# Scheduling of the output-projection weight loads in the even layers: a per-load earliest issue point recorded in the attention loop

A Trainium2 kernel in raw Bass for eight cores, reviewed for correctness before it was run.

## The reference

~~~python
import jax, jax.numpy as jnp
from jax import lax
import numpy as np
D_MODEL = 2048
BATCH = 8
SEQ = 2048
DEPTH = 4
CHUNK = 64
QBLK = 128
EPS = 1e-6
A_HEADS = 8
A_NOPE = 128
A_ROPE = 64
A_VDIM = 128
A_QLORA = 512
A_KVLORA = 256
ROPE_THETA = 10000.0
B_HEADS = 8
B_HDIM = 128
B_PREV = 8
B_BAND = (B_PREV + 1) * CHUNK
REL_CLIP = 128
SG_WIDTH = D_MODEL
SG_GROUPS = 8
SG_LEN = 128
A_WIDTH = A_HEADS * A_VDIM
B_WIDTH = B_HEADS * B_HDIM
AB_WIDTH = A_WIDTH + B_WIDTH
AB_IN = A_QLORA + A_KVLORA + A_ROPE + 3 * B_WIDTH + AB_WIDTH
N_EVEN = (DEPTH + 1) // 2
N_ODD = DEPTH // 2
kernel_name = "hybrid_mla_bandattn_gmlp_sandwich_adaln"
def rmsnorm(x, g):
    xf = x.astype(jnp.float32)
    y = xf * lax.rsqrt(jnp.mean(xf * xf, axis=-1, keepdims=True) + EPS)
    return y.astype(x.dtype) * g
def layernorm(x, g, b):
    xf = x.astype(jnp.float32)
    mu = jnp.mean(xf, axis=-1, keepdims=True)
    var = jnp.mean(jnp.square(xf - mu), axis=-1, keepdims=True)
    return ((xf - mu) * lax.rsqrt(var + EPS)).astype(x.dtype) * g + b
def rope(x, pos):
    half = x.shape[-1] // 2
    freqs = ROPE_THETA ** (-jnp.arange(half, dtype=jnp.float32) / half)
    ang = pos[:, None] * freqs[None, :]
    cos = jnp.cos(ang)[:, None, :].astype(x.dtype)
    sin = jnp.sin(ang)[:, None, :].astype(x.dtype)
    x1, x2 = x[..., :half], x[..., half:]
    return jnp.concatenate([x1 * cos - x2 * sin, x1 * sin + x2 * cos], axis=-1)
def chunk_causal_attention(q, k, v):
    bsz, s_len, h, dk = q.shape
    nb = s_len // QBLK
    scale = dk ** -0.5
    qb = q.reshape(bsz, nb, QBLK, h, dk).swapaxes(0, 1)
    kchunk = jnp.arange(s_len) // CHUNK
    def one(args):
        qi, i = args
        s = jnp.einsum('bqhd,bkhd->bhqk', qi, k, preferred_element_type=jnp.float32) * scale
        qchunk = (i * QBLK + jnp.arange(QBLK)) // CHUNK
        mask = kchunk[None, :] <= qchunk[:, None]
        p = jax.nn.softmax(jnp.where(mask, s, -jnp.inf), axis=-1)
        return jnp.einsum('bhqk,bkhd->bqhd', p.astype(v.dtype), v)
    o = lax.map(one, (qb, jnp.arange(nb)))
    return o.swapaxes(0, 1).reshape(bsz, s_len, h, v.shape[-1])
def chunk_band_attention(q, k, v, rel_table):
    bsz, s_len, h, d = q.shape
    nc = s_len // CHUNK
    scale = d ** -0.5
    pad = ((0, 0), (B_PREV * CHUNK, 0), (0, 0), (0, 0))
    kp = jnp.pad(k, pad)
    vp = jnp.pad(v, pad)
    rel = (B_PREV * CHUNK + jnp.arange(CHUNK))[:, None] - jnp.arange(B_BAND)[None, :]
    bias = rel_table[:, jnp.clip(rel, -REL_CLIP, REL_CLIP) + REL_CLIP].astype(jnp.float32)
    def one(i):
        qi = lax.dynamic_slice_in_dim(q, i * CHUNK, CHUNK, axis=1)
        kb = lax.dynamic_slice_in_dim(kp, i * CHUNK, B_BAND, axis=1)
        vb = lax.dynamic_slice_in_dim(vp, i * CHUNK, B_BAND, axis=1)
        s = jnp.einsum('bqhd,bkhd->bhqk', qi, kb, preferred_element_type=jnp.float32) * scale + bias[None]
        valid = (i - B_PREV) * CHUNK + jnp.arange(B_BAND) >= 0
        p = jax.nn.softmax(jnp.where(valid[None, None, None, :], s, -jnp.inf), axis=-1)
        return jnp.einsum('bhqk,bkhd->bqhd', p.astype(vb.dtype), vb)
    o = lax.map(one, jnp.arange(nc))
    return o.swapaxes(0, 1).reshape(bsz, s_len, h, d)
def mla_band_mixer(h, w_in, g_q, w_uq, g_kv, w_ukv, rel_table, w_out, pos):
    bsz, s_len, _ = h.shape
    z = h @ w_in
    o1 = A_QLORA
    o2 = o1 + A_KVLORA
    o3 = o2 + A_ROPE
    o4 = o3 + B_WIDTH
    o5 = o4 + B_WIDTH
    o6 = o5 + B_WIDTH
    cq, ckv, kr, bq, bk, bv, gate = jnp.split(z, [o1, o2, o3, o4, o5, o6], axis=-1)
    q = (rmsnorm(cq, g_q) @ w_uq).reshape(bsz, s_len, A_HEADS, A_NOPE + A_ROPE)
    q = jnp.concatenate([q[..., :A_NOPE], rope(q[..., A_NOPE:], pos)], axis=-1)
    kv = (rmsnorm(ckv, g_kv) @ w_ukv).reshape(bsz, s_len, A_HEADS, A_NOPE + A_VDIM)
    kr = rope(kr[:, :, None, :], pos)
    k = jnp.concatenate([kv[..., :A_NOPE], jnp.broadcast_to(kr, (bsz, s_len, A_HEADS, A_ROPE))], axis=-1)
    oa = chunk_causal_attention(q, k, kv[..., A_NOPE:]).reshape(bsz, s_len, A_WIDTH)
    shp = (bsz, s_len, B_HEADS, B_HDIM)
    ob = chunk_band_attention(bq.reshape(shp), bk.reshape(shp), bv.reshape(shp), rel_table)
    ob = ob.reshape(bsz, s_len, B_WIDTH)
    y = jnp.concatenate([oa, ob], axis=-1) * jax.nn.silu(gate)
    return y @ w_out
def spatial_gating_mixer(h, w_in, ln_g, ln_b, w_s, b_s, w_out):
    bsz, s_len, _ = h.shape
    u, v, gate = jnp.split(h @ w_in, 3, axis=-1)
    v = layernorm(v, ln_g, ln_b)
    n = s_len // SG_LEN
    dg = SG_WIDTH // SG_GROUPS
    v = v.reshape(bsz, n, SG_LEN, SG_GROUPS, dg)
    cpos = jnp.arange(SG_LEN) // CHUNK
    mask = cpos[None, :] <= cpos[:, None]
    ws = jnp.where(mask[None], w_s, jnp.zeros((), w_s.dtype))
    sv = jnp.einsum('gij,bnjgd->bnigd', ws, v) + b_s.T[:, :, None]
    y = u * sv.reshape(bsz, s_len, SG_WIDTH) * jax.nn.silu(gate)
    return y @ w_out
def setup_inputs(seed: int = 0) -> dict:
    key = jax.random.key(seed)
    ks = jax.random.split(key, 20)
    f32 = jnp.float32
    nrm = lambda k, shp, s: jax.random.normal(k, shp, f32) * s
    return {
        "x": nrm(ks[0], (BATCH, SEQ, D_MODEL), 1.0),
        "c": nrm(ks[1], (BATCH, D_MODEL), 1.0),
        "w_mod": nrm(ks[2], (DEPTH, D_MODEL, 3 * D_MODEL), 0.5 * D_MODEL ** -0.5),
        "b_mod": nrm(ks[3], (DEPTH, 3 * D_MODEL), 0.01),
        "g_pre": 1.0 + nrm(ks[4], (DEPTH, D_MODEL), 0.05),
        "g_post": 1.0 + nrm(ks[5], (DEPTH, D_MODEL), 0.05),
        "ab_w_in": nrm(ks[6], (N_EVEN, D_MODEL, AB_IN), D_MODEL ** -0.5),
        "a_g_q": 1.0 + nrm(ks[7], (N_EVEN, A_QLORA), 0.05),
        "a_w_uq": nrm(ks[8], (N_EVEN, A_QLORA, A_HEADS * (A_NOPE + A_ROPE)), A_QLORA ** -0.5),
        "a_g_kv": 1.0 + nrm(ks[9], (N_EVEN, A_KVLORA), 0.05),
        "a_w_ukv": nrm(ks[10], (N_EVEN, A_KVLORA, A_HEADS * (A_NOPE + A_VDIM)), A_KVLORA ** -0.5),
        "b_rel_bias": nrm(ks[11], (N_EVEN, B_HEADS, 2 * REL_CLIP + 1), 0.5),
        "ab_w_out": nrm(ks[12], (N_EVEN, AB_WIDTH, D_MODEL), AB_WIDTH ** -0.5),
        "sg_w_in": nrm(ks[13], (N_ODD, D_MODEL, 3 * SG_WIDTH), D_MODEL ** -0.5),
        "sg_ln_g": 1.0 + nrm(ks[14], (N_ODD, SG_WIDTH), 0.05),
        "sg_ln_b": nrm(ks[15], (N_ODD, SG_WIDTH), 0.01),
        "sg_w_s": nrm(ks[16], (N_ODD, SG_GROUPS, SG_LEN, SG_LEN), 0.5 * SG_LEN ** -0.5),
        "sg_b_s": 1.0 + nrm(ks[17], (N_ODD, SG_GROUPS, SG_LEN), 0.05),
        "sg_w_out": nrm(ks[18], (N_ODD, SG_WIDTH, D_MODEL), SG_WIDTH ** -0.5),
    }
def reference(x, c, w_mod, b_mod, g_pre, g_post, ab_w_in, a_g_q, a_w_uq, a_g_kv, a_w_ukv,
              b_rel_bias, ab_w_out, sg_w_in, sg_ln_g, sg_ln_b, sg_w_s, sg_b_s, sg_w_out):
    pos = jnp.arange(x.shape[1], dtype=jnp.float32)
    cs = jax.nn.silu(c)
    for l in range(DEPTH):
        mod = cs @ w_mod[l] + b_mod[l]
        shift, scale, gate = jnp.split(mod[:, None, :], 3, axis=-1)
        h = rmsnorm(x, g_pre[l]) * (1 + scale) + shift
        i = l // 2
        if l % 2 == 0:
            y = mla_band_mixer(h, ab_w_in[i], a_g_q[i], a_w_uq[i], a_g_kv[i], a_w_ukv[i],
                               b_rel_bias[i], ab_w_out[i], pos)
        else:
            y = spatial_gating_mixer(h, sg_w_in[i], sg_ln_g[i], sg_ln_b[i], sg_w_s[i],
                                     sg_b_s[i], sg_w_out[i])
        x = x + gate * rmsnorm(y, g_post[l])
    return x
~~~

## The kernel before

This version passed the check below.

Parts that the change does not touch are left out, as marked.

~~~python
import numpy as np
from contextlib import ExitStack
import concourse.bass as bass
import concourse.mybir as mybir
from concourse.bass_utils import run_bass_kernel_spmd
F32 = mybir.dt.float32
BF16 = mybir.dt.bfloat16
AF = mybir.ActivationFunctionType
ALU = mybir.AluOpType
AX = mybir.AxisListType
S = 2048
D = 2048
DEPTH = 4
EPS = 1e-6
NEG = -30000.0
CE = ("pe", "act", "dve", "pool")
class Tok:
    __slots__ = ("name", "w", "r", "closed", "pr", "psum", "at", "hold")
    ALL = []
    def __init__(self, name, psum=False):
        self.name = name
        self.psum = psum
# ... lines 23 to 35 left out
class Prog:
    NS = 8
    def __init__(self, nc, es):
        self.nc = nc
        self.hook = None
        self.sem = {e: es.enter_context(nc.semaphore("s_" + e)) for e in CE}
        self.cnt = {e: 0 for e in CE}
        self.dq = ("sp", "pool", "act")
        self.dsem = {q: [es.enter_context(nc.semaphore("d_%s%d" % (q, i))) for i in range(self.NS)] for q in self.dq}
# ... lines 45 to 57 left out
    def _publish(self, r, w, wp, key, val):
# ... lines 59 to 67 left out
        for t in wp:
# ... lines 69 to 73 left out
            else:
                if t.w.get(key, 0) < val:
                    t.w[key] = val
    def op(self, eng, fn, r=(), w=(), wp=(), sig=True, dma=False, wl=False):
        if not wl:
            self.nops += 1
# ... lines 80 to 85 left out
        if eng != "pe":
            xs = [t for t in (*r, *w, *wp) if t.psum]
            if xs:
# ... lines 89 to 91 left out
                for t in xs:
                    for d_ in (t.w, t.r, t.pr):
                        for k, v in d_.items():
                            if k != eng and waits.get(k, 0) < v:
                                waits[k] = v
                own = waits.get(eng)
# ... lines 98 to 117 left out
        elif xs:
            ownv = 0
            for t in r:
                ownv = max(ownv, t.w.get(eng, 0))
            for t in w:
                if not t.psum:
                    ownv = max(ownv, t.w.get(eng, 0), t.r.get(eng, 0))
            for t in wp:
                ownv = max(ownv, t.r.get(eng, 0))
                if not t.closed:
                    ownv = max(ownv, t.pr.get(eng, 0))
            if ownv:
                waits[eng] = ownv
            else:
                waits.pop(eng, None)
        if dma:
# ... lines 134 to 137 left out
            if self.dval[q][slot] > 0:
                waits[key] = max(waits.get(key, 0), self.dval[q][slot])
            self.dval[q][slot] += 16
            self._publish(r, w, wp, key, self.dval[q][slot])
            inc = (self.dsem[q][slot], 16)
        else:
# ... lines 144 to 153 left out
            else:
# ... lines 155 to 158 left out
                inc = None
        self.stream[eng].append((waits, fn, inc))
        if self.hook is not None and not wl and not self.pend["pe"][0]:
            self.hook()
    def emit(self, eng, e):
        seen = {}
        for waits, fn, inc in self.stream[eng]:
            for k, v in waits.items():
                if seen.get(k, 0) >= v:
                    continue
# ... lines 169 to 176 left out
def build(depth=DEPTH, stop=None):
    Tok.ALL = []
    nc = bass.Bass("TRN2", target_bir_lowering=False)
    def din(name, shape, dt=F32):
        return nc.dram_tensor(name, list(shape), dt, kind="ExternalInput").ap()
    def dscr(name, shape, dt):
        return nc.dram_tensor(name, list(shape), dt).ap()
# ... lines 184 to 206 left out
    out = nc.dram_tensor("out", [S, D], F32, kind="ExternalOutput").ap()
    XS = [dscr("XA", [S, D], F32), dscr("XB", [S, D], F32)]
    MROW = dscr("MROW", [12, D], F32)
    QN = dscr("QN", [8, 128, S], BF16)
    QR = dscr("QR", [4, 128, S], BF16)
    KN = dscr("KN", [8, 128, S], BF16)
    VA = dscr("VA", [S, 1024], BF16)
    BQ = dscr("BQ", [8, 128, S], BF16)
    BK = dscr("BK", [8, 128, S], BF16)
    BV = dscr("BV", [S, 1024], BF16)
    GT = dscr("GT", [S, D], BF16)
    UG = dscr("UG", [16, 128, S], BF16)
    VR = dscr("VR", [S, D], F32)
    es = ExitStack()
    with es:
        def sb(name, shape, dt):
            return es.enter_context(nc.sbuf_tensor(name, list(shape), dt))
        A = sb("A", [128, 16 * 2048], BF16)
        A3 = A[:].rearrange("p (k t) -> p k t", t=2048)
        AR = sb("AR", [128, 142 * 512], BF16)
        WB = [AR[:, 8192 * i:8192 * (i + 1)] for i in range(4)]
        SL = [AR[:, 32768 + 4096 * i:32768 + 4096 * (i + 1)] for i in range(8)]
        HB = [AR[:, 65536 + 2048 * i:65536 + 2048 * (i + 1)] for i in range(2)]
# ... lines 230 to 232 left out
        PS = es.enter_context(nc.psum_tensor("PS", [128, 4096], F32))
# ... lines 234 to 243 left out
        P = Prog(nc, es)
# ... lines 245 to 280 left out
            P.op("pe", lambda e: e.matmul(o, lhsT, rhs, start=start, stop=stop), r=r, w=w, sig=sig)
        def act(o, i, func, r, w=(), wp=(), bias=None, scale=None, accum=None):
            kw = {}
            if bias is not None:
                kw["bias"] = bias
            if scale is not None:
                kw["scale"] = scale
            if accum is not None:
                kw["accum_out"] = accum
            P.op("act", lambda e: e.activation(out=o, in_=i, func=func, **kw), r=r, w=w, wp=wp)
        def ts(eng, o, i, s1, s2, op0, op1, r, w=(), wp=()):
            if s2 is None:
                P.op(eng, lambda e: e.tensor_scalar(o, i, s1, None, op0), r=r, w=w, wp=wp)
            else:
                P.op(eng, lambda e: e.tensor_scalar(o, i, s1, s2, op0, op1), r=r, w=w, wp=wp)
        def stt(eng, o, i0, sc, i1, op0, op1, r, w=(), wp=()):
            P.op(eng, lambda e: e.scalar_tensor_tensor(o, i0, sc, i1, op0, op1), r=r, w=w, wp=wp)
        def tt(eng, o, i0, i1, op, r, w=(), wp=()):
            P.op(eng, lambda e: e.tensor_tensor(o, i0, i1, op), r=r, w=w, wp=wp)
        def cp(eng, o, i, r, w=(), wp=()):
            P.op(eng, lambda e: e.tensor_copy(o, i), r=r, w=w, wp=wp)
        def recip(o, i, r, w=(), wp=()):
            P.op("dve", lambda e: e.reciprocal(o, i), r=r, w=w, wp=wp)
        def mset(eng, o, val, w=(), wp=()):
            P.op(eng, lambda e: e.memset(o, val), w=w, wp=wp)
        def dma(q, o, i, r=(), w=(), wp=(), slow=False):
            if slow:
                P.op(q, lambda e: e.dma_start(out=o, in_=i, allow_slow_non_contiguous=True), r=r, w=w, wp=wp, dma=True)
            else:
                P.op(q, lambda e: e.dma_start(out=o, in_=i), r=r, w=w, wp=wp, dma=True)
        def chk(name):
            if stop == name:
                raise _Stop()
        rr = {"bank": 0, "fm": 0, "w": 0, "st": 0, "b6": 0, "mod": 0}
        def nb():
            b = rr["bank"] % 8
            rr["bank"] += 1
            return b
        def nfm():
            b = 4 * (rr["fm"] % 2)
            rr["fm"] += 1
            return b
        plan = {"bufs": [], "fns": [], "ready": [], "k": 0, "issued": 0}
        WBUF = {"W%d" % i: (WB[i], [WB_t[i]]) for i in range(4)}
        WBUF["V2"] = (AR[:, 32768:40960], [H_t[k] for k in range(0, 4)])
        WBUF["V3"] = (AR[:, 40960:49152], [H_t[k] for k in range(4, 8)])
        def wpump(force=-1):
            while plan["issued"] < len(plan["fns"]):
                j = plan["issued"]
                if j > force and P.nops < plan["ready"][j]:
                    return
                plan["issued"] += 1
                plan["fns"][j]()
        def wload_generic(buf, issue_fn, late=False):
            k = plan["k"]
            plan["k"] += 1
            if P.hook is None:
                plan["fns"].append(issue_fn)
                plan["ready"].append(P.nops if late else max(t.at for t in WBUF[buf][1]))
                issue_fn()
            elif plan["issued"] <= k:
                wpump(k)
        def ring():
            rr["w"] += 1
            return "W%d" % ((rr["w"] - 1) % 4)
        def wload(src, nkc, ncols, bufcols=None, col_off=0, buf=None, deps=()):
            bufcols = bufcols or ncols
            buf = buf or ring()
            ap, toks = WBUF[buf]
            view = ap[:, 0:nkc * bufcols].rearrange("p (k c) -> p k c", c=bufcols)
            def issue():
                P.op("pool", lambda e: e.dma_start(out=view[:, :, col_off:col_off + ncols], in_=src.rearrange("(k p) c -> p k c", p=128)),
                     r=deps, w=toks, dma=True, wl=True)
            wload_generic(buf, issue, len(deps) > 0)
            return view, toks
        def consts():
            dma("pool", identb[:], ident_d[:, :], w=[c_t])
            mset("dve", onesb[:], 1.0, wp=[c_t])
            mset("dve", onesf[:], 1.0, wp=[c_t])
            dma("sp", ccol_t, ccol[:, :], w=[grow_t])
            dma("sp", crep_t[:], crep[:, :], wp=[c_t])
            act(csT[:], ccol_t, AF.Silu, r=[grow_t], wp=[c_t])
            act(csF[:], ccol_t, AF.Silu, r=[grow_t], wp=[c_t])
        mod_seq = [(0, cg) for cg in (4, 5, 6, 7, 0, 1, 2, 3, 8, 9, 10, 11)] + [(l, cg) for l in (1, 2, 3) for cg in range(12)]
        def mod_pre(n):
            if n >= len(mod_seq):
                return
            l, cg = mod_seq[n]
            c0 = (cg % 4) * 512
            dma("sp", brow, b_mod[l:l + 1, cg * 512:(cg + 1) * 512], w=[brow_t])
            if cg // 4 == 1:
                dma("sp", grow, g_pre[l:l + 1, c0:c0 + 512], w=[grow_t])
            elif cg // 4 == 2:
                dma("sp", grow, g_post[l:l + 1, c0:c0 + 512], w=[grow_t])
        def mod_group(l, cg, b=None):
            n = rr["mod"]
            assert mod_seq[n] == (l, cg)
            rr["mod"] += 1
            if n == 0:
                mod_pre(0)
            wv, wt = wload(w_mod[l, :, cg * 512:(cg + 1) * 512], 16, 512)
            if b is None:
                b = nb()
            for kc in range(16):
                mm(bank(b)[0:1, :], csT[:, kc:kc + 1], wv[:, kc, :], kc == 0, kc == 15, r=wt + [c_t], w=[PS_t[b]], sig=(kc == 15))
            mod_fin(n, l, cg, b)
        def mod_fin(n, l, cg, b, inplace=False):
            kind = cg // 4
            c0 = (cg % 4) * 512
            o, ot = (brow, brow_t) if inplace else (row, row_t)
            tt("dve", o, bank(b)[0:1, :], brow, ALU.add, r=[PS_t[b], brow_t], w=[ot])
            if kind == 1:
                stt("dve", o, o, 1.0, grow, ALU.add, ALU.mult, r=[ot, grow_t], w=[ot])
            elif kind == 2:
                tt("dve", o, o, grow, ALU.mult, r=[ot, grow_t], w=[ot])
            m = l * 3 + kind
# ... lines 397 to 399 left out
        def fill():
            if fills:
                fills.pop(0)()
        def mod_dve(acc, acct, get_bank, buf, inplace, gap):
            n = rr["mod"]
            rr["mod"] += 1
            l, cg = mod_seq[n]
            wv, wt = wload(w_mod[l, :, cg * 512:(cg + 1) * 512], 16, 512, buf=buf)
            def part(q):
                for kc in range(4 * q, 4 * q + 4):
# ... lines 410 to 427 left out
        def tick():
            keep = []
            for n, fn in tail:
                if n <= 1:
                    fn()
                else:
                    keep.append((n - 1, fn))
            tail[:] = keep
        def b6():
# ... lines 437 to 444 left out
        def norm_stages(l_out, l_next, Xprev, Xnext):
            AR_, BR_ = 6, 7
# ... lines 447 to 470 left out
                h, ht = HB[t_ % 2], HB_t[t_ % 2]
                act(h, x, AF.Square, r=F_t(xs(t_)), w=s_ + [ht], accum=st[:, c + 7:c + 8])
                act(st[:, c + 8:c + 9], st[:, c + 7:c + 8], AF.Sqrt, r=s_, w=s_, bias=EPS, scale=1.0 / D)
                recip(st[:, c + 9:c + 10], st[:, c + 8:c + 9], r=s_, w=s_)
                stt("dve", y, x, st[:, c + 9:c + 10], Fs(AR_), ALU.mult, ALU.mult, r=F_t(xs(t_)) + F_t(AR_) + s_, w=F_t(ys(t_)))
                tt("pool", h, y, Fs(BR_), ALU.add, r=F_t(ys(t_)) + F_t(BR_), w=[ht])
                ht.hold += 1
            def s3(t_):
                h, ht = HB[t_ % 2], HB_t[t_ % 2]
                ht.hold -= 1
                for q in range(2):
                    b = 6 + q
                    tp = bank(b).bitcast(BF16)
                    for j in range(8):
                        fc = 8 * q + j
                        o, i_ = tp[:, j * 128:(j + 1) * 128], h[:, fc * 128:(fc + 1) * 128]
                        P.op("pe", lambda e, o=o, i_=i_: e.transpose(o, i_, identb[:]), r=[ht, c_t], w=[PS_t[b]], sig=(j == 7))
                    dst = A3[:, 8 * q:8 * q + 8, t_ * 128:(t_ + 1) * 128]
                    src = tp.rearrange("p (c t) -> p c t", t=128)
                    act(dst, src, AF.Copy, r=[PS_t[b]], w=[A_t[8 * q + j][t_] for j in range(8)])
            def hold2(t_):
                return F_t(xs(t_)) + F_t(ys(t_)) + F_t(AR_) + F_t(BR_)
            return load, newst, s1, s2, s3, cols, hold2
        def norm0():
            rep_load(6, 1)
            rep_load(7, 0)
            load, newst, s1, s2, s3, cols, hold2 = norm_stages(None, 0, x_in, None)
            load(0)
            load(1)
            def step(t_):
                if 2 <= t_ <= 17:
                    s3(t_ - 2)
                if t_ < 16:
                    newst(t_)
                    s2(t_)
                if t_ + 2 < 16:
                    load(t_ + 2)
            return step
        def out_norm(l, w_out_l, Xprev, Xnext, make_h, bufs):
            load, newst, s1, s2, s3, cols, hold2 = norm_stages(l, l + 1, Xprev, Xnext)
            ws = []
            for cg in range(4):
                ws.append(wload(w_out_l[:, cg * 512:(cg + 1) * 512], 16, 512, buf=bufs[cg]))
            rep_load(0, l * 3 + 2)
            load(0)
            def more():
                load(1)
                if make_h:
                    rep_load(6, l * 3 + 4)
                    rep_load(7, l * 3 + 3)
            if not tail:
                more()
                more = None
            units = [(t_, cg) for cg in range(4) for t_ in (0, 1)]
            units += [(t_, cg) for t_ in range(2, 14) for cg in range(4)]
            units += [(t_, cg) for cg in range(4) for t_ in (14, 15)]
            tasks = {}
            for u, (t_, cg) in enumerate(units):
                wv, wt = ws[cg]
                if cg == 0:
                    newst(t_)
                b = b6()
                for kc in range(16):
                    mm(bank(b), A3[:, kc, t_ * 128:(t_ + 1) * 128], wv[:, kc, :], kc == 0, kc == 15,
                       r=[A_t[kc][t_]] + wt, w=[PS_t[b]], sig=(kc == 15))
                si, c = cols[t_]
                j = 1 + t_ % 2
                tt("dve", Fs(j)[:, cg * 512:(cg + 1) * 512], bank(b), Fs(0)[:, cg * 512:(cg + 1) * 512], ALU.mult,
                   r=[PS_t[b]] + F_t(0), wp=F_t(j))
                act(bank(b), bank(b), AF.Square, r=[PS_t[b]], w=[st_t[si]] if cg == 0 else [], wp=[] if cg == 0 else [st_t[si]],
                    accum=st[:, c + cg:c + cg + 1])
                if cg == 3:
                    s1(t_)
                    if make_h:
                        tasks.setdefault(u + 1, []).append(later(hold2(t_), lambda t_=t_: s2(t_)))
                        tasks.setdefault(u + 6, []).append(lambda t_=t_: s3(t_))
                    if t_ + 2 < 16:
                        tasks.setdefault(u, []).append(lambda t_=t_: load(t_ + 2))
                tick()
                if more is not None and not tail:
                    more()
                    more = None
                for fn in tasks.pop(u, []):
                    fn()
            for u in sorted(tasks):
                for fn in tasks[u]:
                    tail.append((u - 63, fn))
        def fm_unit(wv, wt, cols, nkc, rhs_fn, b, tg, M=128):
            for kc in range(nkc):
                rhs, rt = rhs_fn(kc, tg)
                mm(bank(b)[0:M, :], wv[:, kc, cols], rhs, kc == 0, kc == nkc - 1, r=wt + rt, w=[PS_t[b]], sig=(kc == nkc - 1))
            tick()
        def fm_block(wv, wt, cols, nkc, rhs_fn, b0, M=128, banks=None):
            for kc in range(nkc):
                for tg in range(4):
                    rhs, rt = rhs_fn(kc, tg)
                    b = b0 + tg
                    mm(bank(b)[0:M, :], wv[:, kc, cols], rhs, kc == 0, kc == nkc - 1, r=wt + rt, w=[PS_t[b]], sig=(kc == nkc - 1))
        def rhs_A(kc, tg):
            return A3[:, kc, tg * 512:(tg + 1) * 512], Ag(kc, tg)
        def tm_tile(t_, rhs_fn, nkc, lhs_fn):
            b = nb()
            for kc in range(nkc):
                lhsT, lt = lhs_fn(kc, t_)
                rhs, rt = rhs_fn(kc)
                mm(bank(b), lhsT, rhs, kc == 0, kc == nkc - 1, r=lt + rt, w=[PS_t[b]], sig=(kc == nkc - 1))
            return b
        def lhs_A(kc, t_):
# ... lines 579 to 587 left out
        RT_t = [Tok("RT%d" % i) for i in range(4)]
        def rope_tm(src, srct, ngr, t_, ta, tb, dst, rtok, wtok):
            cs_ = H32(0)[:, t_ * 64:t_ * 64 + 64]
            c_b = cs_[:, 0:32].unsqueeze(1).to_broadcast([128, 2 * ngr, 32])
            s_b = cs_[:, 32:64].unsqueeze(1).to_broadcast([128, 2 * ngr, 32])
            v3 = src.rearrange("p (g c) -> p g c", c=32)
            tt("dve", ta.rearrange("p (g c) -> p g c", c=32), v3, c_b, ALU.mult, r=srct + [H_t[0]], w=[rtok])
            tt("dve", tb.rearrange("p (g c) -> p g c", c=32), v3, s_b, ALU.mult, r=srct + [H_t[0]], wp=[rtok])
# ... lines 596 to 598 left out
        def even_layer(i, mods, pre):
# ... lines 600 to 607 left out
            names = ["W%d" % ((rr["w"] + k) % 4) for k in range(4)]
            wv, wt = wload(w_in[:, 0:512], 16, 512, deps=F_t(6) + F_t(7) if pre is not None else ())
            bb_ = WBUF["W%d" % (rr["w"] % 4)]
            tok_split(bb_[1][0], LRN_t[6:9])
            wv1, wt1 = wload(w_in[:, 512:832], 16, 320)
            sets = []
            for q, rw in enumerate((AR[:, 69632:70656], bb_[0][:, 5120:6144])):
                sets.append((rw[:, 0:512], rw[:, 512:768], rw[:, 768:960], LRN_t[3 + 3 * q:6 + 3 * q]))
                mset("dve", rw[:, 768:960], 0.0, w=[sets[q][3][2]])
            bc_, bd_ = ring(), ring()
            cq_ap, cq_tk = WBUF[bc_]
            ck_ap, ck_tk = WBUF[bd_]
            cqn = [cq_ap[:, 2048 * k:2048 * k + 2048] for k in range(4)]
            ckvn = [ck_ap[:, 2048 * k:2048 * k + 2048] for k in range(2)]
# ... lines 622 to 679 left out
            tok_join(bb_[1][0], [bb_[1][0]] + LRN_t[6:9])
            bb_[1][0].at = P.nops + 1
            for k in range(2):
                dma("sp", KRz[k][0], ck_ap[:, 4096 + 2048 * k:6144 + 2048 * k], r=ck_tk, w=[KRz[k][1]])
            wkv, wkt = wload(a_w_ukv[i], 2, 2048)
            wkv4 = wkv.rearrange("p k (h c) -> p k h c", c=256)
            bq_ = ring()
            wq4 = WBUF[bq_][0][:, 0:6144].rearrange("p (k h c) -> p k h c", k=4, c=192)
            wqt = WBUF[bq_][1]
            def wq_issue():
                P.op("pool", lambda e: e.dma_start(out=WBUF[bq_][0][:, 0:6144].rearrange("p (k c) -> p k c", c=1536), in_=a_w_uq[i].rearrange("(k p) c -> p k c", p=128)),
                     w=wqt, dma=True, wl=True)
            wload_generic(bq_, wq_issue)
            def rhs_ckv(kc, tg):
                return ckvn[kc][:, tg * 512:(tg + 1) * 512], ck_tk
# ... lines 695 to 715 left out
            def qr_trans():
                t_ = qr_p.pop(0)
                QT = H(3)[:, 512 * (t_ % 2):512 * (t_ % 2) + 512]
# ... lines 719 to 847 left out
        def attn(i, KRz):
            VS = 130
            KB_, VB_ = 2048, 16 * VS
            kvr = []
            o_ = 0
            for par in range(2):
                for kind in "ab":
                    kvr.append((o_, o_ + KB_, o_ + KB_ + VB_))
                    o_ += KB_ + VB_
            hr = [(H_t[k], 2048 * k, 2048 * k + 2048) for k in range(9)]
# ... lines 858 to 860 left out
            for k in range(4):
                ch.append((KV_t[2 * k], kvr[k][0], kvr[k][1]))
                ch.append((KV_t[2 * k + 1], kvr[k][1], kvr[k][2]))
            for k in range(3):
                ch.append((SS_t[k], base_ss + 512 * k, base_ss + 512 * k + 512))
            def tok_map(srcs, dsts):
                for d, lo, hi in dsts:
                    tok_join(d, [t for t, a_, b_ in srcs if a_ < hi and b_ > lo])
            tok_map(hr, ch)
            R0 = AR[:, 32768:]
# ... lines 871 to 880 left out
            PTA = [H(12 + k // 4)[:, 512 * (k % 4):512 * (k % 4) + 512] for k in range(8)]
            PTB = [H(14 + k // 2)[:, 1024 + 512 * (k % 2):1536 + 512 * (k % 2)] for k in range(4)]
            TP = [H(14)[:, k * 256:(k + 1) * 256] for k in range(4)]
# ... lines 884 to 905 left out
            def load_set(kind, m, parts="qrg"):
# ... lines 907 to 912 left out
                if "q" in parts:
                    dma("sp", slots[cq], (QN if kind == "a" else BQ)[n][:, gs], r=[QN_t[n] if kind == "a" else BQ_t[n]], w=[SS_t[cq]])
                if kind == "a" and "r" in parts:
                    dma("sp", slots[cr], QR[n // 2][:, gs], r=[QR_t[n // 2]], w=[SS_t[cr]])
                if "g" in parts:
# ... lines 918 to 934 left out
            def run():
                items = []
                for n in range(8):
                    for q, its in enumerate((a_items(n), b_items(n))):
                        ws_ = [(3 if q == 0 else 2) * sum(t[2] for t in it[5]) for it in its]
                        tot, c_ = sum(ws_), 0
                        for w_, it in zip(ws_, its):
                            items.append((n + (c_ + 0.5 * w_) / tot + 0.04 * q, q, it))
                            c_ += w_
                items = [it[2] for it in sorted(items, key=lambda z: z[:2])]
                st8 = {"a": 0, "b": 0, "tp": 0, "rc": 0}
                live = {}
# ... lines 947 to 964 left out
                def s_stage(x):
                    it = items[x]
                    kind, n, G, first, last, tl, masks, bias = it
                    width = max(t[3] + t[2] for t in tl)
                    b = take()
                    pst = [PS_t[b]]
# ... lines 971 to 983 left out
                    cb_ = crep_t[:, i * 8 + n:i * 8 + n + 1]
                    if kind == "b" and G == 0 and first:
                        ts("dve", bt[n % 2], bt[n % 2], cb_, 1.0 / scl["b"], ALU.subtract, ALU.mult, r=[bt_t[n % 2], c_t], w=[bt_t[n % 2]])
                    kr, krt = KRz[n % 2]
                    for j, (kt, c0, N, off) in enumerate(tl):
                        lastj = j == len(tl) - 1
                        mm(ps[:, off:off + N], k_[:, kt * 128:(kt + 1) * 128], slots[cq][:, qo + c0:qo + c0 + N], True, kind == "b",
                           r=[kt_, SS_t[cq]], w=pst, sig=(kind == "b" and lastj))
                        if kind == "a":
                            mm(ps[:, off:off + N], kr[:, kt * 128:(kt + 1) * 128], slots[cr][:, qo + c0:qo + c0 + N], False, True,
                               r=[krt, SS_t[cr]], w=pst, sig=lastj)
                    if bias:
# ... lines 996 to 1007 left out
                def pv_stage(x):
                    it = items[x]
                    kind, n, G, first, last, tl, masks, bias = it
                    pt, ptt = live.pop(x)
                    k_, kt_, v_, vt_ = kv(kind, n)
                    if first:
                        obank[kind] = take_o()
                    ob = obank[kind]
                    mms = [(kt, c0 // 128 + q, off + 128 * q) for kt, c0, N, off in tl for q in range(N // 128)]
                    for j, (kt, qb, off) in enumerate(mms):
                        lastj = j == len(mms) - 1
                        mm(bank(ob)[:, qb * 129:qb * 129 + 129], pt[:, off:off + 128], v_[:, kt, 0:129], first and j == 0, last and lastj,
                           r=[vt_] + ptt, w=[PS_t[ob]], sig=lastj)
                    if last:
                        evict(x, kind, n, G, ob)
                def evict(x, kind, n, G, ob):
                    ri = st8["rc"] % 5
                    st8["rc"] += 1
                    rc = st[:, 12 * ri:12 * ri + 2]
                    ti = st8["tp"] % 4
                    st8["tp"] += 1
                    cg_ = set_of(kind, n, G // 2)[2]
                    chunk = n if kind == "a" else 8 + n
                    O = bank(ob)[:, 0:258].rearrange("p (b c) -> p b c", c=129)
                    recip(rc.unsqueeze(2), O[:, :, 128:129], r=[PS_t[ob]], w=[st_t[ri]])
                    gsl = slots[cg_][:, (G % 2) * 256:(G % 2) * 256 + 256]
                    for q in range(2):
                        stt("dve", TP[ti][:, q * 128:(q + 1) * 128], O[:, q, 0:128], rc[:, q:q + 1], gsl[:, q * 128:(q + 1) * 128], ALU.mult, ALU.mult,
                            r=[PS_t[ob], st_t[ri], SS_t[cg_]], wp=[TP_t[ti]])
                    free_o(ob)
                    def trans():
                        tb_ = take_o()
                        tp = bank(tb_).bitcast(BF16)
                        for q in range(2):
                            o, i_ = tp[:, q * 128:(q + 1) * 128], TP[ti][:, q * 128:(q + 1) * 128]
                            P.op("pe", lambda e, o=o, i_=i_: e.transpose(o, i_, identb[:]), r=[TP_t[ti], c_t], w=[PS_t[tb_]], sig=(q == 1))
                        cp("dve", A3[:, chunk, G * 256:(G + 1) * 256], tp[:, 0:256], r=[PS_t[tb_]], w=[A_t[chunk][2 * G], A_t[chunk][2 * G + 1]])
                        free_o(tb_)
                    todo.append((x + 4, trans))
                    if G % 2 == 1:
                        load_set(kind, 4 * n + G // 2 + 3)
                    if G == 7:
                        load_kv(kind, n + 2)
                LA = 5
                x = 0
                while x < len(items) + LA or todo:
                    due = [z for z in todo if z[0] <= x - LA]
                    todo[:] = [z for z in todo if z[0] > x - LA]
                    for z in due:
                        z[1]()
                    if x < len(items):
                        s_stage(x)
                    if LA <= x < len(items) + LA:
                        pv_stage(x - LA)
                    x += 1
                tok_map(ch, hr)
                tok_join(H_t[9], SS_t[3:7])
                tok_join(H_t[11], SS_t[7:11])
                tok_join(HB_t[0], SS_t[11:15])
                tok_join(H_t[12], PTA_t[0:4])
                tok_join(H_t[13], PTA_t[4:8])
                tok_join(H_t[14], TP_t + PTB_t[0:2])
                tok_join(H_t[15], bt_t + PTB_t[2:4])
            return early, run
        SG_t = [Tok("SG%d" % k) for k in range(8)]
        BN_t = [Tok("BN%d" % k) for k in range(4)]
        def odd_layer(i):
            w_in = sg_w_in[i]
            base = rr["w"] % 4
            rr["w"] += 2
            def Wn(j):
                return "W%d" % ((base + j) % 4)
            E = Fs(4)
            Ev = E.rearrange("p (c i) -> p c i", i=128)
            wsT = H(10)[:, 0:1024].rearrange("p (g i) -> p g i", i=128)
            wsb = H(10)[:, 1024:2048].rearrange("p (g j) -> p g j", j=128)
            bsr = H32(11)
            bsrow = H32(12)[0:1, :]
            def sgb(k):
                return H(14 + k // 4)[:, (k % 4) * 512:(k % 4) * 512 + 512]
            def prep_load():
                P.op("pool", lambda e: e.dma_start(out=wsb, in_=sg_w_s[i].rearrange("g i j -> i g j")), w=[H_t[10]], dma=True)
                dma("sp", bsrow, sg_b_s[i:i + 1, :], w=[H_t[12]])
                tok_split(row_t, BN_t + [LN_t])
                dma("sp", lng_t, lng_col[:, i * 16:(i + 1) * 16], w=[LN_t])
                dma("sp", lnb_t, lnb_col[:, i * 16:(i + 1) * 16], wp=[LN_t])
            def prep_compute():
                mset("dve", wsb[0:64, :, 64:128], 0.0, w=[H_t[10]])
                for half in range(2):
                    b = b6()
                    for j in range(4):
                        g = half * 4 + j
                        mm(bank(b)[:, j * 128:(j + 1) * 128], wsb[:, g, :], identb[:], True, True, r=[H_t[10], c_t], w=[PS_t[b]], sig=(j == 3))
                    cp("dve", H(10)[:, half * 512:(half + 1) * 512], bank(b), r=[PS_t[b], H_t[10]], w=[H_t[10]])
# ... lines 1102 to 1118 left out
            for cg in range(4):
                def load_pair(cg=cg):
                    wg_ = wload(w_in[:, 4096 + cg * 512:4096 + (cg + 1) * 512], 16, 512, buf=Wn(2 * (cg % 2)))
                    wu_ = wload(w_in[:, cg * 512:(cg + 1) * 512], 16, 512, buf=Wn(2 * (cg % 2) + 1))
                    wts[cg] = (wg_, wu_)
                wts[cg] = load_pair
            sgof, ubof = {}, {}
            def unit(kind, fc, tg):
# ... lines 1127 to 1133 left out
                fill()
                if nun >= 10 and (nun - 10) % 9 == 0 and (nun - 10) // 9 < nmod:
                    mod_dve(H32(13)[:, 0:512], [H_t[13]], b6, "V2" if (nun // 9) % 2 else "V3", True, 2)
                b = b6()
                if kind == "g":
                    fm_unit(wts[cg][0][0], wts[cg][0][1], cs_, 16, rhs_A, b, tg)
                    if fc == 0 and tg == 0:
                        tok_split(H_t[14], SG_t[0:4])
                        tok_split(H_t[15], SG_t[4:8])
# ... lines 1143 to 1146 left out
                else:
                    fm_unit(wts[cg][1][0], wts[cg][1][1], cs_, 16, rhs_A, b, tg)
                    ubof[fc, tg] = b
                if (fc, tg) in sgof and (fc, tg) in ubof:
                    k_, b = sgof.pop((fc, tg)), ubof.pop((fc, tg))
                    tt("dve", ug[:, tg * 512:(tg + 1) * 512], bank(b), sgb(k_), ALU.mult, r=[PS_t[b], SG_t[k_]], wp=[ugt])
# ... lines 1153 to 1175 left out
            for cg in range(4):
                vs.append(wload(w_in[:, 2048 + cg * 512:2048 + (cg + 1) * 512], 16, 512, buf=(Wn(0), Wn(1), "V2", "V3")[cg]))
            bn = AR[:, 69632:70656].bitcast(F32)
            def load_ug(n):
# ... lines 1180 to 1182 left out
            def spatial(n, q):
# ... lines 1184 to 1196 left out
                tt("pool", A3[:, 4 * q:4 * q + 4, n * 128:(n + 1) * 128], tmp.rearrange("p (c t) -> p c t", t=128), ug[:, 4 * q:4 * q + 4, :], ALU.mult,
                   r=[TM_t[ti], H_t[12 + n % 2]], w=[A_t[4 * q + j][n] for j in range(4)])
                if q == 3 and n + 2 < 16:
                    load_ug(n + 2)
            load_ug(0)
# ... lines 1202 to 1206 left out
            for t_ in range(16):
                c = (t_ % 4) * 32
                s_ = [BN_t[t_ % 4]]
                for cg in range(4):
# ... lines 1211 to 1219 left out
                    if cg == 3:
# ... lines 1221 to 1228 left out
                        for q in range(4):
                            tasks.setdefault(u + 2 + q, []).append(later([H_t[10], H_t[12 + t_ % 2], H_t[14 + t_ % 2]] + F_t(4), lambda t_=t_, q=q: spatial(t_, q)))
                    for fn in tasks.pop(u, []):
                        fn()
            for u_ in sorted(tasks):
                for fn in tasks[u_]:
                    tail.append((u_ - u, fn))
            tail.append((max(tasks) - u, lambda: (tok_join(H_t[11], TM_t), tok_join(row_t, BN_t + [LN_t]))))
            return [Wn(2), Wn(3), Wn(0), Wn(1)]
        TM_t = [Tok("TM%d" % k) for k in range(2)]
        LN_t = Tok("LN")
        def whole():
# ... lines 1241 to 1247 left out
            for l in range(depth):
                i = l // 2
                if l % 2 == 0:
                    even_layer(i, 12, step0 if l == 0 else None)
                    bufs = [ring() for _ in range(4)]
                    w_out_l = ab_w_out[i]
                else:
                    bufs = odd_layer(i)
                    w_out_l = sg_w_out[i]
                chk("mix%d" % l)
                Xnext = out if l + 1 == depth else XS[(l + 1) % 2]
                out_norm(l, w_out_l, Xcur, Xnext, l + 1 < depth, bufs)
                chk("out%d" % l)
                Xcur = Xnext
# ... lines 1262 to 1303 left out
def _host_inputs(inputs, b):
# ... lines 1305 to 1315 left out
    TB = tab[:, :, idx]
# ... lines 1317 to 1340 left out
_NC = {}
# ... lines 1342 to 1359 left out
~~~

## The change

The weight loads are planned in a first pass and hoisted in a second, each as soon as its buffer is free. For the even layers this puts all four `w_out` loads close together, ahead of or early in attention. The change records the op count at the start of type "a" heads 2 to 5 and uses those counts as a lower bound for the four loads. The weight traffic is thereby spread over the attention phase and still arrives before the output projection.

~~~diff
--- before.py
+++ after.py
@@ -319,8 +319,9 @@
         def nfm():
             b = 4 * (rr["fm"] % 2)
             rr["fm"] += 1
             return b
+        marks = [0] * 4
         plan = {"bufs": [], "fns": [], "ready": [], "k": 0, "issued": 0}
         WBUF = {"W%d" % i: (WB[i], [WB_t[i]]) for i in range(4)}
         WBUF["V2"] = (AR[:, 32768:40960], [H_t[k] for k in range(0, 4)])
         WBUF["V3"] = (AR[:, 40960:49152], [H_t[k] for k in range(4, 8)])
@@ -330,29 +331,29 @@
                 if j > force and P.nops < plan["ready"][j]:
                     return
                 plan["issued"] += 1
                 plan["fns"][j]()
-        def wload_generic(buf, issue_fn, late=False):
+        def wload_generic(buf, issue_fn, late=False, floor=0):
             k = plan["k"]
             plan["k"] += 1
             if P.hook is None:
                 plan["fns"].append(issue_fn)
-                plan["ready"].append(P.nops if late else max(t.at for t in WBUF[buf][1]))
+                plan["ready"].append(P.nops if late else max([floor] + [t.at for t in WBUF[buf][1]]))
                 issue_fn()
             elif plan["issued"] <= k:
                 wpump(k)
         def ring():
             rr["w"] += 1
             return "W%d" % ((rr["w"] - 1) % 4)
-        def wload(src, nkc, ncols, bufcols=None, col_off=0, buf=None, deps=()):
+        def wload(src, nkc, ncols, bufcols=None, col_off=0, buf=None, deps=(), floor=0):
             bufcols = bufcols or ncols
             buf = buf or ring()
             ap, toks = WBUF[buf]
             view = ap[:, 0:nkc * bufcols].rearrange("p (k c) -> p k c", c=bufcols)
             def issue():
                 P.op("pool", lambda e: e.dma_start(out=view[:, :, col_off:col_off + ncols], in_=src.rearrange("(k p) c -> p k c", p=128)),
                      r=deps, w=toks, dma=True, wl=True)
-            wload_generic(buf, issue, len(deps) > 0)
+            wload_generic(buf, issue, len(deps) > 0, floor)
             return view, toks
         def consts():
             dma("pool", identb[:], ident_d[:, :], w=[c_t])
             mset("dve", onesb[:], 1.0, wp=[c_t])
@@ -509,9 +510,9 @@
         def out_norm(l, w_out_l, Xprev, Xnext, make_h, bufs):
             load, newst, s1, s2, s3, cols, hold2 = norm_stages(l, l + 1, Xprev, Xnext)
             ws = []
             for cg in range(4):
-                ws.append(wload(w_out_l[:, cg * 512:(cg + 1) * 512], 16, 512, buf=bufs[cg]))
+                ws.append(wload(w_out_l[:, cg * 512:(cg + 1) * 512], 16, 512, buf=bufs[cg], floor=marks[cg] if l % 2 == 0 else 0))
             rep_load(0, l * 3 + 2)
             load(0)
             def more():
                 load(1)
@@ -1055,8 +1056,11 @@
                     todo[:] = [z for z in todo if z[0] > x - LA]
                     for z in due:
                         z[1]()
                     if x < len(items):
+                        kind, n, G, first = items[x][:4]
+                        if kind == "a" and first and G == 0 and 2 <= n < 6:
+                            marks[n - 2] = P.nops
                         s_stage(x)
                     if LA <= x < len(items) + LA:
                         pv_stage(x - LA)
                     x += 1
~~~

## The check

The check is the build for the chip, then a run in the instruction-level simulator with its race detector on. The run must end, and the outputs must be finite and agree with the reference within bounds. The ways it can end:

A. it passes
B. a data race: two accesses to the same memory (SBUF, PSUM or DRAM) that nothing orders, a PSUM bank conflict among them
C. a semaphore race: a wait that different increments can meet, or an increment or clear that is not ordered with a wait and can change what the wait sees
D. deadlock or hang: instructions wait on each other for ever, whether the build finds the cycle, the simulator stops, or the run times out
E. NaN or inf turns up in an output or on the way
F. wrong values: finite, but they differ from the reference by more than the check allows
G. a read of memory that was never written or still holds another tile's data, or an access out of bounds
H. the build refuses the kernel: no space, an operand or instruction that the hardware rules do not allow, or a check of the builder such as low-precision accumulation
I. the chip stops the program with an error

## The review, before the run

The change alters only when four DMAs per even layer enter the pool stream. It adds no instruction, buffer, semaphore or shape. The questions are whether a later position can break ordering, and whether the bookkeeping is sound.

**Two-pass bookkeeping.** `floor` is used only under `if P.hook is None`, where `ready` is appended. The second pass reads the stored list. In the first pass `attn.run` executes before `out_norm` of the same layer, so `marks[cg]` is fresh at the `wload` call. Layer 2 overwrites layer 0's marks only after layer 0's `ready` values were stored. The second pass rewrites `marks`, but the hooked branch of `wload_generic` ignores `floor`. Weight loads carry `wl=True` and do not advance `P.nops`, so a mark names the same op in both passes.

**Index range.** `2 <= n < 6` gives `marks[0]` to `marks[3]`. Items sort by head with a fractional offset, so the marks ascend. An unset mark would be 0, which is the old behaviour.

**Liveness.** `wpump` issues strictly in plan order, so a held load blocks those behind it. After the `w_out` entries come the odd layer's loads. Those that target W buffers must wait for `out_norm` to finish reading all four. The V2 and V3 loads need `H_t[0..7]`, which attention holds until `tok_map(ch, hr)`. All four marks lie before that point. If a mark were too late, `elif plan["issued"] <= k: wpump(k)` forces the load at its call, before its first matmul is traced. No wait on a later op can arise: each DMA waits only on ops already in the streams, so no cycle forms.

**SBUF hazards on W0..W3.** The new value is `max([floor] + [t.at ...])`, never earlier than the old one. The previous readers are therefore already traced, and the write-after-read wait comes from the same tokens (`w=toks`). The opposite danger is another user of the W region between the old and new positions. A user through the tokens would have raised `t.at`. An untracked user would already have collided with the early load in the passing version. The visible attention buffers start at `R0 = AR[:, 32768:]`, past the four W buffers, which end at 32768. The split and rejoined buffer `bb_` keeps its `.at = P.nops + 1`, which the `max` includes.

**Reads by the projection.** `out_norm` matmuls carry `r=[A_t[kc][t_]] + wt`. The DMA publishes its slot value on those tokens before the matmuls are traced, so PE waits for the load in either position.

**Unsignalled PE work.** The hook fires only when `not self.pend["pe"][0]`. A load inserted in attention cannot land inside an unsignalled matmul group such as the "a" score pair or the PV chain. `wpump` cannot recurse, because `wl` ops do not call the hook.

**Semaphores.** Pool DMAs use eight slots. Each issue waits for the slot's previous total, then adds 16. The slot is chosen when the DMA is traced, so moving a load renumbers consistently. Two DMAs never share a slot in flight.

**Python scope.** `kind, n, G, first = items[x][:4]` makes these names local to `run`; `n` already was. `s_stage`, `pv_stage` and `evict` take or unpack their own copies, and `trans` closes over `evict`'s. The item tuple has eight fields with these four first. `marks` is mutated by index, so no `nonlocal` is needed, and `l` is a parameter of `out_norm`.

**PSUM, shapes, numerics.** No bank, operand, dtype or DRAM source changes. The same bytes go to the same buffers.

The place that deserves the least trust is head-of-line blocking in `wpump` combined with the omitted code: the reset between passes, and helpers inside `run` that might read the rebound names. The visible code gives no sign of either, and the reset served the previous version with the same state.

Chances: A 95%, B 1.5%, C 0.5%, D 1%, E 0.3%, F 0.7%, G 0.3%, H 0.5%, I 0.2%.

Forecast: A.

## The result

The version passed the check. It also gave the right result on a Trainium2 chip.

## Which parts matter

Each of these was run through the same check:

- the change without its part at lines 513 to 1059 (from `ws.append(wload(w_out_l[:, cg * 512:(cg + 1) * 512], 16, 512, buf=bufs`) of the kernel before: passed the check

## Why

The change can only move four weight loads per even layer later in the trace. Each move is bounded on both sides by visible code.

**Lower bound.** The planned point is `max([floor] + [t.at for t in WBUF[buf][1]])`. The floor can raise it but never put it below the buffer's own `at`. Storing `floor` alone could have let a load be traced ahead of a later reader of the same W buffer. That reader would then have been ordered after the new bytes and multiplied by `w_out` instead of its own weights (not run).

**Upper bound.** `out_norm` still calls `wload` before its matmuls. In the hooked pass, `elif plan["issued"] <= k:` followed by `wpump(k)` issues anything not yet issued, because the test `j > force` excuses entries up to `k` from the `ready` comparison. A mark that is too late therefore costs overlap, not correctness. Without that force, matmuls could have been traced before the DMA that feeds them (not run).

**Same clock in both passes.** The marks are values of `P.nops`, which advances only under `if not wl:`. The weight loads pass `wl=True`, so moving them does not renumber other ops. Had they counted, a mark taken in the planning pass could have named a different place in the second pass. The forced issue would still give the upper bound, but the recorded `at` values, which give the lower bound, could drift too (not run).

**Marks and their use.** `marks[n - 2]` with `2 <= n < 6` fills indices 0 to 3, and `marks[cg]` reads 0 to 3. An index of `n` would have left the list at head 4. `ready` is fixed when layer 0 calls `wload`, before layer 2's attention overwrites the marks. The guard `l % 2 == 0` keeps odd layers at floor 0. Without it they would see marks from the preceding even layer, and `max` would still keep the load behind its readers.

**Ordering on the machine.** The load names the buffer with `w=toks`, and the projection names it with `r=[A_t[kc][t_]] + wt`, at either position. The source is a slice of `ab_w_out[i]`, passed with no `deps`, so moving the read meets no dependency on computed data. The hook requires `not self.pend["pe"][0]`, so the hook does not place a load while PE work is pending a signal. In the DMA path each slot waits for its previous total before `self.dval[q][slot] += 16`, so two DMAs do not fill one count together.

**No cycle.** The DMA is appended to the pool stream in trace order and takes its waits from what is already published. Later loads queue behind it in plan order in the builder, and later pool instructions queue behind it in the pool stream; its own waits are on work already traced.

**What the runs settle.** The full version passed and gave the right result on the chip. The version without lines 513 to 1059 also passed. That version keeps the `floor` parameter but never supplies it, so it schedules as before; its pass is consistent with inert plumbing and says nothing more about the moved loads.

Not settled: the dependency code in `Prog.op` and the driver of the two passes are partly left out, no run removed `max` or the forced issue, and no timing is shown.

## On a chip

The check looks for a wait that different increments can meet. The Trainium skill ("DMA: Bandwidth & Descriptors") says that on the chip DMAs in flight on one semaphore can satisfy each other's counts, and the code's per-slot wait guards against that. Here the chip run also gave the right result. Nothing shown says whether the later loads made the kernel faster.

## The review in hindsight

The forecast was right. The deciding step was that the new value is "never earlier than the old one", so write-after-read protection from `t.at` is kept. It was paired with the observation that `wpump(k)` forces a late load before its first matmul is traced. Together they confine each load to the interval between the buffer's last recorded use and its first new read, whatever the marks contain.

The check that `wl=True` loads leave `P.nops` alone was also needed, since the planned numbers have meaning only if both passes count alike. The doubt about the reset between passes was fairly placed in left-out code, and the passing run gives no sign of trouble there. The review says that odd-layer loads into W buffers wait until all four are read; each waits for its own buffer, and the first is free before the others, but still after the marks. No flaw that bears on the outcome stands out.

## What to carry to other kernels

When a change delays a prefetch, check two bounds: it must be placed after the buffer's last old reader and be ordered after that reader, and it must be placed before the first new reader, which must be ordered after its completion. Look for the `max` and the forced issue that enforce them. When positions are recorded in one pass and replayed in another, check that the moved operations do not advance the counter. Where DMAs reuse a semaphore and waits name the count of one of them rather than the total of all in flight, as here, confirm that each is ordered after the previous total before adding its own.
